# A change to a kernel

A Trainium2 kernel in Tile for eight cores. Each change is traced through the code before it is run; then its result is given, and at the end why.

## The inputs

From the reference program:

~~~python
D_MODEL = 2048
BATCH = 1
SEQ = 256
DEPTH = 1
CHUNK = 64
NORM_EPS = 1e-6
GDN_HEADS = 8
GDN_HEAD_DIM = 128
GDN_WIDTH = GDN_HEADS * GDN_HEAD_DIM
GDN_CONV = 4
ATT_HEADS = 8
ATT_HEAD_DIM = 128
ATT_WIDTH = ATT_HEADS * ATT_HEAD_DIM
ATT_LEFT_CHUNKS = 8
BAND = (ATT_LEFT_CHUNKS + 1) * CHUNK
REL_MAX = 256
REL_SIZE = REL_MAX + CHUNK
D_FF = 5504
IN_SPLIT = (GDN_WIDTH, GDN_WIDTH, GDN_WIDTH, GDN_WIDTH, GDN_HEADS, GDN_HEADS,
            ATT_WIDTH, ATT_WIDTH, ATT_WIDTH, D_MODEL, D_MODEL)
IN_WIDTH = sum(IN_SPLIT)
kernel_name = "hybrid_gdn_chunkattn_macaron_block"
_drawn_inputs = setup_float32
def setup_float32(seed: int = 0) -> dict:
    key = jax.random.key(0)
    ks = jax.random.split(key, 24)
    f32 = jnp.float32
    L = DEPTH
    nrm = lambda k, shape, fan_in: jax.random.normal(k, shape, f32) * (fan_in ** -0.5)
    gain = lambda k, shape: 1.0 + 0.02 * jax.random.normal(k, shape, f32)
    dt = jnp.exp(jax.random.uniform(ks[8], (L, GDN_HEADS), f32, math.log(1e-3), math.log(1e-1)))
    return {
        "x": jax.random.normal(ks[0], (BATCH, SEQ, D_MODEL), f32),
        "ffn1_norm": gain(ks[1], (L, D_MODEL)),
        "ffn1_w_gate": nrm(ks[2], (L, D_MODEL, D_FF), D_MODEL),
        "ffn1_w_up": nrm(ks[3], (L, D_MODEL, D_FF), D_MODEL),
        "ffn1_w_down": nrm(ks[4], (L, D_FF, D_MODEL), D_FF),
        "mix_norm": gain(ks[5], (L, D_MODEL)),
        "w_in": nrm(ks[6], (L, D_MODEL, IN_WIDTH), D_MODEL),
        "gdn_conv": nrm(ks[7], (L, GDN_CONV, 3 * GDN_WIDTH), GDN_CONV),
        "gdn_A_log": jnp.log(jax.random.uniform(ks[9], (L, GDN_HEADS), f32, 1.0, 16.0)),
        "gdn_dt_bias": dt + jnp.log(-jnp.expm1(-dt)),
        "gdn_out_norm": gain(ks[10], (L, GDN_HEAD_DIM)),
        "att_q_norm": gain(ks[11], (L, ATT_HEAD_DIM)),
        "att_k_norm": gain(ks[12], (L, ATT_HEAD_DIM)),
        "att_rel_bias": 0.1 * jax.random.normal(ks[13], (L, ATT_HEADS, REL_SIZE), f32),
        "w_branch_gdn": nrm(ks[14], (L, GDN_WIDTH, D_MODEL), GDN_WIDTH),
        "w_branch_att": nrm(ks[15], (L, ATT_WIDTH, D_MODEL), ATT_WIDTH),
        "w_out": nrm(ks[16], (L, D_MODEL, D_MODEL), D_MODEL),
        "ffn2_norm": gain(ks[17], (L, D_MODEL)),
        "ffn2_w_gate": nrm(ks[18], (L, D_MODEL, D_FF), D_MODEL),
        "ffn2_w_up": nrm(ks[19], (L, D_MODEL, D_FF), D_MODEL),
        "ffn2_w_down": nrm(ks[20], (L, D_FF, D_MODEL), D_FF),
    }
def setup_float32(seed=0):
    import zlib
    import numpy as np
    out = dict(_drawn_inputs(seed))
    spreads = {}
    factors = {'ffn1_norm': 5.903,
     'mix_norm': 5.132,
     'gdn_out_norm': 8.0,
     'att_q_norm': 8.0,
     'att_k_norm': 8.0,
     'att_rel_bias': 29.238,
     'ffn2_norm': 22.304}
    for name, (base, spread) in spreads.items():
        noise = np.random.default_rng([zlib.crc32(name.encode()), seed]).standard_normal(out[name].shape)
        drawn = base * np.exp(spread * noise) if base else spread * noise
        out[name] = __import__('jax').numpy.asarray(drawn.astype(out[name].dtype))
    for name, factor in factors.items():
        out[name] = (out[name] * factor).astype(out[name].dtype)
    return out
def setup_inputs():
    return {k: jnp.asarray(v).astype(jnp.bfloat16) for k, v in setup_float32(0).items()}
~~~

## The kernel

This version passes the check below. Parts that the changes do not touch are left out, as marked.

~~~python
import numpy as np
import concourse.bass as bass
from concourse import mybir
F32 = mybir.dt.float32
BF = mybir.dt.bfloat16
H16 = mybir.dt.float16
ACT = mybir.ActivationFunctionType
OP = mybir.AluOpType
AX = mybir.AxisListType
ALL = ("core_a", "core_b", "hbm")
T = 256
EPS = 1e-6
NF = 5
TAIL = 48
def input_shard_spec():
    col = (None, None, ALL)
    return {
        "ffn1_w_gate": col, "ffn1_w_up": col, "ffn1_w_down": col,
        "ffn2_w_gate": col, "ffn2_w_up": col, "ffn2_w_down": col,
        "w_branch_gdn": col, "w_branch_att": col, "w_out": col,
        "mix_norm": (None, ALL), "ffn2_norm": (None, ALL),
        "gdn_A_log": (None, ALL), "gdn_dt_bias": (None, ALL),
        "att_rel_bias": (None, ALL, None),
    }
def _tables():
    sel = np.zeros((8, 128, 2), np.float32)
    for p in range(8):
        for r in range(8):
            sel[p, r * 16 + p, 0] = 1
            sel[p, r * 16 + 8 + p, 1] = 1
    return sel
def kernel(tc, ins, outs):
    nc = tc.nc
    PE, DVE, SC, GP, SP = nc.tensor, nc.vector, nc.scalar, nc.gpsimd, nc.sync
    G = [list(range(8))]
# ... lines 36 to 40 left out
    with contextlib.ExitStack() as es:
        sb = es.enter_context(tc.sbuf_pool(name="sb", bufs=1))
        ps = es.enter_context(tc.psum_pool(name="ps", bufs=1))
        def S(shape, dt, name, tag=None, bufs=None):
            kw = {}
            if tag:
                kw["tag"] = tag
            if bufs:
                kw["bufs"] = bufs
            return sb.tile(shape, dt, name=name, **kw)
        cnt = [0]
        def acc():
            cnt[0] += 1
            return ps.tile([128, 2, T], F32, name=f"acc{cnt[0]}", tag="acc", bufs=4)
        def misc(shape=(128, 512), dt=F32):
            cnt[0] += 1
            return ps.tile(list(shape), dt, name=f"misc{cnt[0]}", tag="misc", bufs=3)
        def att(shape=(128, 512), dt=F32):
            cnt[0] += 1
            return ps.tile(list(shape), dt, name=f"att{cnt[0]}", tag="att", bufs=1)
        C = {"order": False}
        def pe(i):
            if C["order"]:
                dep(i, C.get("pe"), False)
                C["pe"] = i
            return i
        def mm(o, l, r, start, stop):
            return pe(PE.matmul(o, l, r, start=start, stop=stop))
        def mma(o, l, r, start, stop):
            return pe(PE.matmul(o, l, r, start=start, stop=stop, skip_group_check=True))
        def tr(o, i, ident):
            return pe(PE.transpose(o, i, ident))
        def dep(ins, on, sync=True):
            if on is not None:
                tc.add_manual_dep(ins.ins, on.ins.name, mybir.DependencyInfo(
                    mybir.DependencyClass.Sync if sync else mybir.DependencyClass.NoSync,
                    mybir.DependencyReason.DATA), reason="order")
        flight = []
        def load(dst, src, kb, on=None, window=2048, **kw):
            i = SP.dma_start(out=dst, in_=src, **kw)
            dep(i, on)
            tot = kb
            for j_, k_ in reversed(flight):
                if tot + k_ > window:
                    dep(i, j_)
                    break
                tot += k_
            flight.append((i, kb))
            return i
# ... lines 90 to 99 left out
        MC = [(0, 384), (384, 304)]
        def load_gu(pre, i, nm, on=None, split=4, window=2048):
            o, n = MC[i]
            w = S([128, 16, n], BF, f"{pre}{nm}{i}", tag=f"w{nm}{i}")
            k = 16 // split
            parts = []
            for q in range(split):
                parts.append(lambda q=q: load(w[:, q * k:(q + 1) * k, :], ins[f"{pre}_w_{nm}"][0, q * k * 128:(q + 1) * k * 128, o:o + n]
                                              .rearrange("(k p) c -> p k c", p=128), 4 * n // split, on, window))
            return w, parts
        def issue(parts):
            for f in parts:
                f()
        def load_d(pre, p, on=None, window=2048):
            v = ins[f"{pre}_w_down"][0].rearrange("(r f) c -> f r c", r=8)
            n = 128 if p < NF else TAIL
            w = S([n, 8, 256], BF, f"{pre}dn{p}", tag=f"wdn{p}")
            load(w[:], v[p * 128:p * 128 + n], 512, on, window)
            return w
        K = {}
        def consts():
            SP.dma_start(out=nrow[0:2, :], in_=ins["mix_norm"][0, :].rearrange("(k p) -> k p", p=128))
            SP.dma_start(out=nrow[2:4, :], in_=ins["ffn2_norm"][0, :].rearrange("(k p) -> k p", p=128))
            for i, n in enumerate(("att_q_norm", "att_k_norm", "gdn_out_norm")):
                SP.dma_start(out=nrow[4 + i:5 + i, :], in_=ins[n][0:1, :])
            xo = S([128, 2, 256], BF, "xo")
            SP.dma_start(out=xo[:], in_=ins["x"][0, :, bass.ds(pid * 256, 256)].rearrange("(t p) c -> p t c", p=128))
            sel = S([128, 2], F32, "sel")
            SP.dma_start(out=sel[:], in_=sel_d[bass.ds(pid * 128, 128), :])
            alog = S([128, 1], BF, "alog")
            SP.dma_start(out=alog[:], in_=bass.AP(ins["gdn_A_log"], 0, [[0, 128], [1, 1]]), allow_slow_non_contiguous=True)
            dtb = S([128, 1], BF, "dtb")
            SP.dma_start(out=dtb[:], in_=bass.AP(ins["gdn_dt_bias"], 0, [[0, 128], [1, 1]]), allow_slow_non_contiguous=True)
            cwr = S([12, 128], BF, "cwr")
            for i in range(3):
                SP.dma_start(out=cwr[i * 4:i * 4 + 4, :], in_=ins["gdn_conv"][0, :, bass.ds(pid * 128 + i * 1024, 128)])
            rel = ins["att_rel_bias"]
            Ha = S([128, 128], BF, "Ha")
            Hb = S([128, 128], BF, "Hb")
            GP.memset(Ha[:], -1e30)
            SP.dma_start(out=Ha[0:64, 64:128], in_=bass.AP(rel, 0, [[1, 64], [1, 64]]))
            SP.dma_start(out=Ha[64:128, :], in_=bass.AP(rel, 0, [[1, 64], [1, 128]]))
            SP.dma_start(out=Hb[:], in_=bass.AP(rel, 64, [[1, 128], [1, 128]]))
            wab = S([128, 2, 16], BF, "wab")
            SP.dma_start(out=wab[:], in_=ins["w_in"][0][bass.ds(pid * 256, 256), 4096:4112].rearrange("(k p) c -> p k c", p=128))
            K.update(xo=xo, sel=sel, alog=alog, dtb=dtb, cwr=cwr, Ha=Ha, Hb=Hb, wab=wab)
        wg1, wu1 = [], []
        for i in range(2):
            g_, gp_ = load_gu("ffn1", i, "gate", None, 4, 6144)
            u_, up_ = load_gu("ffn1", i, "up", None, 4, 6144)
            wg1.append(g_)
            wu1.append(u_)
            for x_, y_ in zip(gp_, up_):
                issue([x_, y_])
        consts()
        wd1 = [load_d("ffn1", p, None, 1536) for p in range(6)]
        win = ins["w_in"][0]
        segs = {"gq": 0, "gk": 1024, "gv": 2048, "gz": 3072, "aq": 4112, "ak": 5136, "av": 6160}
        wi = {}
        xo, sel, alog, dtb, cwr, Ha, Hb, wab = [K[n] for n in ("xo", "sel", "alog", "dtb", "cwr", "Ha", "Hb", "wab")]
        def load_seg(n, on=None, half=None):
            if n not in wi:
                wi[n] = S([128, 16, 128], BF, "wi_" + n, tag="wi_" + n)
            ks = slice(0, 16) if half is None else slice(half * 8, half * 8 + 8)
            load(wi[n][:, ks, :], win[ks.start * 128:ks.stop * 128, bass.ds(pid * 128 + segs[n], 128)]
                 .rearrange("(k p) c -> p k c", p=128), 1024 if half is None else 512, on)
        def load_gate(n, o, on=None):
            w = S([128, 16, 256], BF, "wi_" + n)
            load(w[:], win[:, bass.ds(pid * 256 + o, 256)].rearrange("(k p) c -> p k c", p=128), 1024, on)
            wi[n] = w
        wbr = {}
        def load_br(n, on=None):
            if not wbr:
                C["wbr"] = S([128, 2, 8, 256], BF, "wbr", tag="wx")
            w = C["wbr"][:, len(wbr)]
            load(w, ins["w_branch_" + n][0].rearrange("(h p) c -> p h c", p=128), 512, on)
            wbr[n] = w
# ... lines 177 to 192 left out
        onesb = S([128, 128], BF, "onesb")
        GP.memset(onesb[:], 1.0)
        onesf = S([128, 128], F32, "onesf")
# ... lines 196 to 198 left out
        LN = lambda o, i, scale=1.0: sact(out=o, in_=i, func=ACT.Ln, bias=epsc[:], scale=scale)
        def rs(o, i, scale, tmp):
            LN(tmp, i, scale)
            return sact(out=o, in_=tmp, func=ACT.Exp, scale=-0.5)
        def sigmoid(v, src):
            sact(out=v, in_=src, func=ACT.Exp, scale=-1.0)
            sact(out=v, in_=v, func=ACT.Ln, bias=onesf[:, 0:1])
            sact(out=v, in_=v, func=ACT.Exp, scale=-1.0)
        tab = {"pre": None}
        def table(name, after=None):
            i = SC.preload_act_table_set(name)
            dep(i, after, False)
            tab["pre"] = i
        def sact(**kw):
            i = SC.activation(**kw)
            dep(i, tab["pre"], False)
            return i
        tn = ["L128", "L64", "U64", "L32", "U32", "Ld", "Ud", "caus", "J"]
        masks = S([128, len(tn), 128], BF, "masks")
        M = {n: masks[:, i, :] for i, n in enumerate(tn)}
        def make_masks():
            def asel(v, pattern, op, base, cm):
                GP.affine_select(out=v, in_=v, pattern=pattern, compare_op=op, fill=0.0, base=base, channel_multiplier=cm)
# ... lines 222 to 249 left out
        DVE.tensor_copy(out=n1f[:], in_=pn[:])
        wt = S([128, 16, 112], BF, "wt")
        GP.memset(wt[:, :, 48:64], 0.0)
        hT = S([128, 16, T], BF, "hT", tag="big8a")
# ... lines 254 to 268 left out
        for t in range(2):
            dep(sact(out=junk[:], in_=xt[t], func=ACT.Square, accum_out=ssq0[:, t:t + 1]), lastev, False)
        def bcast_row(colap, dst):
            p = misc()
            for t in range(2):
                mm(p[:, t * 128:(t + 1) * 128], colap[:, t:t + 1].to_broadcast([128, 128]), idf, start=True, stop=True)
            DVE.tensor_copy(out=dst, in_=p[:, 0:256])
# ... lines 276 to 280 left out
        table("silu_and_others", last_exp)
        def ffn_up(pre, wg, wu, rhs_of, halves, rbc, cc, recvs, acts, after=None, mid=None):
            for gi_, ms in enumerate(((0, 1, 2), (3, 4, 5))):
                banks = {m: acc() for m in ms}
                started = set()
                def part(m, h, kts):
                    cs = slice(0, T) if h is None else slice(h * 128, (h + 1) * 128)
                    for kt in kts:
                        st = m not in started
                        started.add(m)
                        r = rhs_of(kt, h)
                        c = (m - ms[0]) * 128
                        if m < 5:
                            mma(banks[m][:, 0, cs], wg[gi_][:, kt, c:c + 128], r, st, kt == 15)
                            C["part"] = mma(banks[m][:, 1, cs], wu[gi_][:, kt, c:c + 128], r, False, kt == 15)
                        else:
                            mma(banks[m][0:112, 0, cs], wt[:, kt, :], r, st, kt == 15)
                if gi_ == 1:
                    for q in range(4):
                        qs = slice(q * 4, q * 4 + 4)
                        DVE.tensor_copy(out=wt[:, qs, 0:48], in_=wg[1][:, qs, 256:304])
                        DVE.tensor_copy(out=wt[:, qs, 64:112], in_=wu[1][:, qs, 256:304])
                    hs = [None]
                else:
                    hs = halves
                if pre == "f1":
                    for q in range(4):
                        for m in (ms if gi_ == 0 else (3, 4)):
                            part(m, None, range(q * 4, q * 4 + 4))
                    if gi_ == 1:
                        part(5, None, range(16))
                else:
                    for h in hs:
                        for m in ms:
                            part(m, h, range(16))
                        if h == 0:
                            mid(C["part"])
                for m in ms:
                    n = 128 if m < 5 else TAIL
                    g = S([n, T], F32, pre + f"g{m}", tag="ffg", bufs=2)
                    u = S([n, T], F32, pre + f"u{m}", tag="ffu", bufs=2)
                    a = S([n, T], BF, pre + f"a{m}", tag=f"ffa{m}")
                    gp = banks[m][0:n, 0, :]
                    up, rb = (banks[m][:, 1, :], rbc) if m < 5 else (banks[m][64:112, 0, :], rbc[64:112])
                    DVE.tensor_tensor(out=g[:], in0=gp, in1=rbc[0:n], op=OP.mult)
                    C["silu"] = sact(out=g[:], in_=g[:], func=ACT.Silu)
                    DVE.tensor_tensor(out=u[:], in0=up, in1=rb, op=OP.mult)
                    fin_ = DVE.tensor_tensor(out=a[:], in0=g[:], in1=u[:], op=OP.mult)
                    inc = cc.remote_dma_broadcast_einops(acts[m][:], a[:], remote_sem=recvs[m],
                                                         repeat="R p f -> S p R f")
                    cc.wait_inc(recvs[m], inc, acquire=[acts[m][:]])
                    if after:
                        after(m, fin_)
        def act_tiles(pre):
            return [S([128 if m < 5 else TAIL, 8, T], BF, f"{pre}act{m}", tag=f"act{m}") for m in range(6)]
        acts1 = act_tiles("f1")
        st1 = S([8, T], F32, "st1")
        abg = S([128, T], F32, "abg", tag="abg")
        oatt_all = S([128, 8, T], BF, "oatt_all", tag="of0")
        ogdn_all = S([128, 2, 8, 128], BF, "ogdn_all", tag="of1")
# ... lines 341 to 344 left out
        def coll(shared, n):
            with tc.collective(replica_groups=G, shared_outs=[s_[:] for s_ in shared], sems=n) as cc:
                C["cc"], C["s"] = cc, list(cc.sems)
                yield cc
        def send(dst, src, pat="R p f -> S p R f"):
            s = C["s"].pop()
            d = dst if isinstance(dst, bass.AP) else dst[:]
            inc = C["cc"].remote_dma_broadcast_einops(d, src if isinstance(src, bass.AP) else src[:], remote_sem=s, repeat=pat)
            C["cc"].wait_inc(s, inc, acquire=[d])
        wg2, wu2, wd2 = [None] * 2, [None] * 2, [None] * 6
        with coll(shared, 13) as cc:
            recvs = [C["s"].pop() for _ in range(6)]
            def after1(m, on):
                if m == 5:
                    load_seg("gk", on)
            ffn_up("f1", wg1, wu1, lambda kt, h: hT[:, kt, :], [None], rbc1, cc, recvs, acts1, after1)
            table("natural_log_exp_and_others", C["silu"])
            pn = misc((128, 7), BF)
# ... lines 363 to 387 left out
            def residual_send(pre, yb, coef, base, normf, xall, st, with_ab=None, after=None):
                xT = base
                wc = S([128, 2], F32, pre + "wc")
                DVE.tensor_scalar(out=wc[:], in0=normf, scalar1=coef, scalar2=None, op0=OP.mult)
                xw = [S([128, T], F32, pre + f"xw{j}", tag="ffg", bufs=2) for j in range(2)]
                for j in range(2):
                    DVE.tensor_scalar(out=xw[j][:], in0=base[:, j, :], scalar1=normf[:, j:j + 1], scalar2=None,
                                      op0=OP.mult)
                pay = [S([128, T], BF, pre + f"pay{j}", tag=f"pay{j}") for j in range(2)]
                sq = S([128, 2, T], BF, pre + "sq", tag="sq")
                sp_ps = misc()
                if with_ab is not None:
                    ab_ps = misc()
                for j in range(2):
                    pi = DVE.scalar_tensor_tensor(out=pay[j][:], in0=yb[j][:, 0, :], scalar=wc[:, j:j + 1],
                                                  in1=xw[j][:], op0=OP.mult, op1=OP.add)
                    send(xall[j], pay[j])
                    if j == 0:
                        load_seg("gq", pi, 0)
                    DVE.scalar_tensor_tensor(out=xT[:, j, :], in0=yb[j][:, 0, :], scalar=coef, in1=base[:, j, :],
                                             op0=OP.mult, op1=OP.add)
                    sact(out=sq[:, j, :], in_=xT[:, j, :], func=ACT.Square)
                    mma(sp_ps[:, 0:256], onesb[:], sq[:, j, :], j == 0, j == 1)
                    if with_ab is not None:
                        mma(ab_ps[0:16, 0:256], with_ab[:, j, :], pay[j][:], j == 0, j == 1)
                ss = S([1, T], F32, pre + "ss", tag="ss")
                DVE.tensor_copy(out=ss[:], in_=sp_ps[0:1, 0:256])
                send(st, ss, "R p f -> S (R p) f")
                if with_ab is not None:
                    abp = S([16, T], F32, pre + "abp")
                    pi = DVE.tensor_copy(out=abp[:], in_=ab_ps[0:16, 0:256])
                    send(abg, abp, "R p f -> S (R p) f")
                if after:
                    after(1, pi)
                return xT
            def stats(pre, st, rbc, on):
                p = misc()
                for t in range(2):
                    C["st"] = mm(p[:, t:t + 1], st[:, t * 128:(t + 1) * 128], onesf[0:8, 0:1], start=True, stop=True)
                    dep(C["st"], on, False)
                tm = S([128, 2], F32, pre + "tm")
                rc = S([128, 2], F32, pre + "rc")
                C["exp"] = rs(rc[:], p[:, 0:2], 1.0 / 2048, tm[:])
                bcast_row(rc, rbc)
                return rc
            def after_x1(j, on):
                load_seg("gq", on, 1)
                load_seg("gv")
                load_seg("aq")
            x1T = residual_send("x1", yb, 0.5, xoT, nmixf, x1all, st1, wab, after_x1)
            for n in ("ak", "av", "gz"):
                load_seg(n)
            load_gate("ga", 9232)
            load_gate("gg", 7184)
            wo = S([128, 16, 256], BF, "wo")
            load_br("att")
            load_br("gdn")
            load(wo[:], ins["w_out"][0].rearrange("(k p) c -> p k c", p=128), 1024)
# ... lines 446 to 452 left out
            H = [slice(0, 128), slice(128, 256)]
            def first(bank):
                st = bank.name not in opened
                opened.add(bank.name)
                return st
            def proj(bank, h, w, j, rs_=range(8)):
                for r in rs_:
                    mma(bank[:, h, :], w[:, 2 * r + j, :], x1all[j][:, r, :], first(bank), j == 1 and r == 7)
            def projv(bank, h, w, j, t):
                for r in range(8):
                    mma(bank[:, h, H[t]], x1all[j][:, r, H[t]], w[:, 2 * r + j, :], first(bank), j == 1 and r == 7)
            units, done = [], set()
            def unit(name, size, fn):
                units.append((name, size, fn))
            def fill(n):
                while n > 0 and units:
                    name, size, fn = units.pop(0)
                    fn()
                    done.add(name)
                    n -= size
            def need(name):
                while name not in done:
                    assert units, name
                    fill(1)
            B = {}
            def bank(n):
                if n not in B:
                    B[n] = acc()
                return B[n]
            def proj_units(n, bn, h):
                for j in range(2):
                    for x in range(2):
                        unit(f"{n}{j}{x}", 4, lambda j=j, x=x: proj(bank(bn), h, wi[n], j, range(4 * x, 4 * x + 4)))
            AR = {}
            dsz = {F32: 4, BF: 2, H16: 2}
            def arena(name, tag, nbytes):
                AR[name] = [S([128, nbytes // 2], BF, "ar_" + name, tag=tag), 0, nbytes]
            def V(name, dt, *shape):
                if name not in AR:
                    arena(name, "wi_" + name, 4096)
                t_, o, cap = AR[name]
                n = int(np.prod(shape))
                nb = n * dsz[dt]
                assert o + nb <= cap, (name, o, nb, cap)
                AR[name][1] = o + nb
                v = t_[:, o // 2:(o + nb) // 2]
                if dt is not BF:
                    v = v.bitcast(dt)
                if len(shape) == 2:
                    v = v.rearrange("p (a b) -> p a b", b=shape[1])
                elif len(shape) == 3:
                    v = v.rearrange("p (a b c) -> p a b c", b=shape[1], c=shape[2])
                return v
            T_ = {}
            def att_norm():
                aqk = V("gq", F32, 2, 256)
                DVE.tensor_tensor(out=aqk, in0=B["C"][:], in1=rbc2[:].unsqueeze(1).to_broadcast([128, 2, T]), op=OP.mult)
                asq = V("gv", BF, 512)
                sact(out=asq, in_=aqk.rearrange("p s t -> p (s t)"), func=ACT.Square)
                T_.update(aqk=aqk, asq=asq)
# ... lines 513 to 526 left out
            def att_v():
                vtok = S([128, 2, 128], H16, "vtok", tag="ffa3")
                for t in range(2):
                    DVE.tensor_scalar(out=vtok[:, t, :], in0=B["D"][:, 0, H[t]], scalar1=rc2[:, t:t + 1],
                                      scalar2=None, op0=OP.mult)
                T_["vtok"] = vtok
# ... lines 533 to 552 left out
            def att_tr():
                pt = att((128, 3, 128), H16)
                for i, (qt, kb) in enumerate(((0, 0), (1, 0), (1, 1))):
                    tr(pt[:, i, :], T_["prb"][qt][:, H[kb]], idh)
                PT = S([128, 3, 128], H16, "PT")
                DVE.tensor_copy(out=PT[:], in_=pt[:])
                T_["PT"] = PT
            def att_out():
                vtok, PT = T_["vtok"], T_["PT"]
                p = att()
                mma(p[:, 0:128], vtok[:, 0, :], PT[:, 0, :], True, True)
                mma(p[:, 128:256], vtok[:, 0, :], PT[:, 1, :], False, False)
                mma(p[:, 128:256], vtok[:, 1, :], PT[:, 2, :], False, True)
                oatt = S([128, T], BF, "oatt", tag="ffa0")
                DVE.tensor_copy(out=oatt[:], in_=p[:, 0:256])
                send(oatt_all, oatt)
            def z_gate():
                zf = V("gv", F32, 256)
                DVE.tensor_tensor(out=zf, in0=B["D"][:, 1, :], in1=rbc2[:], op=OP.mult)
                ze = V("gv", F32, 256)
                sigmoid(ze, zf)
                DVE.scalar_tensor_tensor(out=zf, in0=zf, scalar=nf[:, 6:7], in1=ze, op0=OP.mult, op1=OP.mult)
                T_["zf"] = zf
            def gate_mm(h, n, c, j):
                b = bank(f"G{h}")[:].rearrange("p a (b t) -> p (a b) t", t=128)
                s = {"ga": 0, "gg": 2}[n] + c
                for r in range(8):
                    mma(b[:, s, :], wi[n][:, 2 * r + j, c * 128:c * 128 + 128], x1all[j][:, r, H[h]], first(bank(f"G{h}")),
                        j == 1 and r == 7)
            gates = {}
            def gate_fin(h):
                s_ = V("aq", F32, 4, 128)
                DVE.tensor_tensor(out=s_, in0=B[f"G{h}"][:].rearrange("p a (b t) -> p (a b) t", t=128),
                                  in1=rbc2[:, H[h]].unsqueeze(1).to_broadcast([128, 4, 128]), op=OP.mult)
                sigmoid(s_, s_)
                gates[h] = s_
            def gate_units(h):
                for n in ("ga", "gg"):
                    for c in range(2):
                        for j in range(2):
                            unit(f"{n}{h}{c}{j}", 4, lambda n=n, c=c, j=j: gate_mm(h, n, c, j))
                unit(f"gates{h}", 0, lambda: gate_fin(h))
            proj_units("gq", "A", 0)
            proj_units("gv", "B", 0)
            proj_units("aq", "C", 0)
            proj_units("ak", "C", 1)
            unit("A1", 0, att_norm)
            for j in range(2):
                for t in range(2):
                    unit(f"av{j}{t}", 4, lambda j=j, t=t: projv(bank("D"), 0, wi["av"], j, t))
                    if (j, t) == (0, 1):
                        unit("A2", 2, att_norm2)
            unit("A3", 0, att_v)
            proj_units("gz", "D", 1)
            units.insert(-2, ("A4", 3, att_scores))
            unit("z", 0, z_gate)
            gate_units(0)
            k_ = [u[0] for u in units].index("ga010")
            units.insert(k_, ("A5", 2, att_tr))
            k_ = [u[0] for u in units].index("gg000")
            units.insert(k_, ("A6", 2, att_out))
            bA = bank("A")
            for j in range(2):
                proj(bA, 1, wi["gk"], j)
            bank("B")
            rbc2 = S([128, T], F32, "rbc2")
            rc2 = stats("s1", st1, rbc2[:], None)
            for i in range(6):
                arena(f"s{i}", f"act{i}", 4096)
            arena("big", "big8a", 8192)
# ... lines 623 to 631 left out
            def conv_in(n):
                s, b, h = src[n]
                DVE.tensor_tensor(out=xp[:, s, 4:4 + T], in0=B[b][:, h, :], in1=rbc2[:], op=OP.mult)
            def conv(n):
                s = src[n][0]
                cps[n] = misc()
                o = cps[n][:, 0:256]
                for k in range(4):
                    mma(o, dg[:, s * 4 + k, :], xp[:, s, k + 1:k + 1 + T], k == 0, k == 3)
            def silu(n):
                o = cps[n][:, 0:256]
                e = V("big", F32, 256)
                sigmoid(e, o)
                y[n] = V("s3", H16, 256)
                DVE.tensor_tensor(out=y[n], in0=e, in1=o, op=OP.mult)
            qk = {}
            sqs = bscf[:, 784:784 + 512]
            def l2sq(n):
                sq_ = sqs[:, 0:256] if n == "k" else sqs[:, 256:512]
                sact(out=sq_, in_=y[n], func=ACT.Square)
                return sq_
            def l2n(n, sq_):
                p = misc()
                mm(p[:, 0:256], onesb[:], sq_, start=True, stop=True)
                rn = V("big", F32, 256)
                LN(rn, p[:, 0:256])
                if n == "q":
                    sact(out=rn, in_=rn, func=ACT.Exp, scale=-0.5, bias=lnq[:])
                else:
                    sact(out=rn, in_=rn, func=ACT.Exp, scale=-0.5)
                qk[n] = V("s3", H16, 256)
                DVE.tensor_tensor(out=qk[n], in0=y[n], in1=rn, op=OP.mult)
# ... lines 664 to 689 left out
            U = U_t[:]
# ... lines 691 to 705 left out
            E = V("s0", H16, 2, 128)
# ... lines 707 to 729 left out
            PW = [V("s4", H16, 2, 2, 128) for _ in range(2)]
            XX = [V("s4", H16, 2, 2, 128) for _ in range(2)]
# ... lines 732 to 742 left out
            def lm(n):
                for o, a_ in (("L", eL), ("U", eT)):
                    if n + o == "128U":
                        continue
                    EM[o + n] = V("s1" if n != "64" else "s0", H16, 2, 128)
                    GP.tensor_tensor(out=EM[o + n], in0=a_, in1=bc2(M[o + n]), op=OP.mult)
                    Lm[o + n] = V("s5", H16, 2, 128)
                    GP.tensor_tensor(out=Lm[o + n], in0=kks, in1=EM[o + n], op=OP.mult)
            def prod(lev, lhs, rhs):
                p = misc()
                pv = p[:].rearrange("p (s t i) -> p s t i", s=2, t=2)
                for sd in range(2):
                    for t in range(2):
                        mm(pv[:, sd, t], lhs[:, 1 - sd, t], rhs[:, sd, t], start=True, stop=True)
                return pv
            def power(lev):
                pv = prod(lev, PW[lev % 2], PW[lev % 2])
                for sd in range(2):
                    SC.copy(out=PW[(lev + 1) % 2][:, sd], in_=pv[:, sd])
            def accum(lev):
                pv = prod(lev, PW[lev % 2], XX[(lev + 1) % 2])
                DVE.tensor_tensor(out=XX[lev % 2], in0=pv, in1=XX[(lev + 1) % 2], op=OP.add)
            fill(4)
            power(0)
            lm("32")
            fill(4)
            conv("v")
            power(1)
            accum(1)
            silu("v")
            fill(4)
            l2n("q", sq_)
            qT = qk["q"]
            power(2)
            accum(2)
            fill(4)
            accum(3)
            lm("64")
            lm("128")
            cT = V("s2", H16, 2, 128)
            GP.tensor_tensor(out=cT, in0=E, in1=bc2(M["caus"]), op=OP.mult)
            eG1 = V("s0", H16, 128)
# ... lines 785 to 788 left out
            beG = S([128, 1], F32, "beG")
            sact(out=beG[:], in_=Gc[:, 1:2], func=ACT.Exp)
            DVE.tensor_tensor(out=beG[:], in0=beG[:], in1=beta[:, 1:2], op=OP.mult)
            fill(4)
            Tm, Tt = XX[1][:, 0], XX[1][:, 1]
            AqT = None
            for n in ("32", "64", "128"):
                last = n == "128"
                X = V("big", H16, 2, 128)
# ... lines 798 to 802 left out
                if not last:
                    Y = V("big", H16, 2, 128)
                    p2 = misc()
                    pv2 = p2[:, 0:256].rearrange("p (t i) -> p t i", t=2)
                    for t in range(2):
                        mm(pv2[:, t], Lm["U" + n][:, t, :], Tm[:, t, :], start=True, stop=True)
                    sact(out=Y, in_=pv2, func=ACT.Copy, scale=-1.0)
                fill(4)
                nT = V("s3", H16, 2, 128)
                p = misc()
                pv = p[:, 0:256].rearrange("p (t i) -> p t i", t=2)
                for t in range(2):
                    mma(pv[:, t], idh, Tt[:, t, :], t == 0, False)
                for t in range(2):
                    mma(pv[:, t], Tm[:, t, :], X[:, t, :], False, True)
                DVE.tensor_copy(out=nT, in_=pv)
                if not last:
# ... lines 820 to 822 left out
                    for t in range(2):
                        mma(pv2[:, t], idh, Tm[:, t, :], t == 0, False)
                    for t in range(2):
                        mma(pv2[:, t], Tt[:, t, :], Y[:, t, :], False, True)
                    SC.copy(out=nM, in_=pv2)
                    Tm = nM
                Tt = nT
                fill(4)
                if n == "32":
                    p = misc((128, 512), H16)
                    for t in range(2):
# ... lines 834 to 852 left out
            p0 = misc()
            mm(p0[:, 0:128], Tt[:, 0, :], vb0, start=True, stop=True)
            uw1 = V("s2", H16, 2, 128)
            p1 = misc()
            mm(p1[:, 0:256], Tt[:, 1, :], vk1, start=True, stop=True)
            DVE.tensor_copy(out=u0, in_=p0[:, 0:128])
            SC.copy(out=uw1, in_=p1[:, 0:256].rearrange("p (t i) -> p t i", t=2))
            fill(4)
            S1 = V("s5", H16, 128)
            p0 = misc()
            mm(p0[:, 0:128], kdec0, u0, start=True, stop=True)
            po = [misc(), None]
            mma(po[0][:, 0:128], u0, AqT[:, 0, :], True, True)
            HT = V("s5", H16, 128)
            p1 = misc()
# ... lines 868 to 876 left out
            def gdn_out(h):
                sact(out=osq[:, H[h]], in_=po[h][:, 0:128], func=ACT.Square)
                DVE.tensor_tensor(out=oz[:, H[h]], in0=po[h][:, 0:128], in1=zf[:, H[h]], op=OP.mult)
            def gdn_out2(h):
                pn2 = misc()
                mm(pn2[:, 0:128], onesb[:], osq[:, H[h]], start=True, stop=True)
                rs(orn[:, H[h]], pn2[:, 0:128], 1.0 / 128, orn[:, H[h]])
                DVE.tensor_tensor(out=og[h][:], in0=oz[:, H[h]], in1=orn[:, H[h]], op=OP.mult)
                send(ogdn_all[:, h], og[h])
            gdn_out(0)
            fill(4)
            po[1] = misc()
            mma(po[1][:, 0:128], uw1[:, 0, :], AqT[:, 1, :], True, False)
            mma(po[1][:, 0:128], S1, HT, False, True)
            gdn_out2(0)
            gdn_out(1)
            fill(4)
            gdn_out2(1)
            need("gates0")
        mall = S([128, 2, 8, 2, 128], BF, "mall", tag="wgate1")
        x1w = [S([128, T], F32, f"x1w{j}", tag="ffg", bufs=2) for j in range(2)]
        for j in range(2):
            GP.tensor_scalar(out=x1w[j][:], in0=x1T[:, j, :], scalar1=nf2f[:, j:j + 1], scalar2=None, op0=OP.mult)
        mg = [S([128, 2, 128], BF, f"mg{h}", tag=f"mgfo{h}") for h in range(2)]
        def br(h, n):
            b = bank(f"P{h}")
            bv = b[:].rearrange("p a (b t) -> p (a b) t", t=128)
            o = 0 if n == "att" else 2
            for j in range(2):
                for r in range(8):
                    mma(bv[:, o + j, :], wbr[n][:, r, j * 128:(j + 1) * 128],
                        oatt_all[:, r, H[h]] if n == "att" else ogdn_all[:, h, r, :], first(b), r == 7)
            t_ = V("ak", F32, 2, 128)
            DVE.tensor_tensor(out=t_, in0=bv[:, o:o + 2, :], in1=gates[h][:, o:o + 2, :], op=OP.mult)
            return t_
        with coll([mall], 2) as cc:
            gate_units(1)
            t1 = [None, None]
            need("ga110")
            t1[0] = br(0, "att")
            need("gg100")
            t2 = br(0, "gdn")
            mgi = DVE.tensor_tensor(out=mg[0][:], in0=t2, in1=t1[0], op=OP.add)
            send(mall[:, 0].rearrange("p r j t -> p r (j t)"), mg[0][:].rearrange("p j t -> p (j t)"))
            need("gates1")
            t1[1] = br(1, "att")
            t2 = br(1, "gdn")
            mgi = DVE.tensor_tensor(out=mg[1][:], in0=t2, in1=t1[1], op=OP.add)
            send(mall[:, 1].rearrange("p r j t -> p r (j t)"), mg[1][:].rearrange("p j t -> p (j t)"))
        for p in range(2):
            wd2[p] = load_d("ffn2", p, mgi, 800)
        x2all = S([128, 2, 8, 2, 128], BF, "x2all", tag="xa")
        st2 = S([8, 2, 128], F32, "st2", tag="abg")
        x2T = x1T
        rbc3 = S([128, T], F32, "rbc3", tag="rbc13")
        sqh = []
        with coll([x2all, st2], 4) as cc:
# ... lines 934 to 949 left out
            for h in range(2):
# ... lines 951 to 955 left out
                send(st2[:, h, :], ss, "R p f -> S (R p) f")
            g1, g1p = load_gu("ffn2", 1, "gate", pi, 4, 1200)
            u1, u1p = load_gu("ffn2", 1, "up", pi, 4, 1200)
            wg2[1], wu2[1] = g1, u1
            for i in range(4):
                g1p[i]()
                u1p[i]()
            for p in range(2, 6):
                wd2[p] = load_d("ffn2", p, None, 1536)
        C["order"] = False
        acts2 = act_tiles("f2")
        fin = [S([128, 8, 256], BF, f"fin{t}", tag=f"of{t}") for t in range(2)]
        with tc.collective(replica_groups=G, shared_outs=[s[:] for s in acts2 + fin], sems=8) as cc:
            sems = list(cc.sems)
            recvs = [sems.pop() for _ in range(6)]
            def rhs2(kt, h):
                return x2all[:, :, kt // 2, kt % 2, :] if h is None else x2all[:, h, kt // 2, kt % 2, :]
            def mid(on):
                stats("s2", st2[:].rearrange("r h t -> r (h t)"), rbc3[:], on)
                table("silu_and_others", C["exp"])
            ffn_up("f2", wg2, wu2, rhs2, [0, 1], rbc3, cc, recvs, acts2, None, mid)
            x2k = S([128, 2, 2, 128], F32, "x2k", tag="wi_gk")
            p = misc()
# ... lines 979 to 997 left out
~~~

## The check

Each version is built for the chip and then run in the instruction-level simulator with its race detector on. The run must end, and the outputs must be finite and agree with the reference within bounds. A version can fail by a data race, a semaphore race, a deadlock, NaN or inf, wrong values, a read of memory that it has not written, or a refusal by the build. The simulator fills memory that was never written with NaN and refuses most reads of bytes that still belong to an earlier tile. Tile gives a tile its slot at its first write; tiles of one tag take their slots in the order in which the code first writes them, while other ready work may be reordered; a deadlock over slots is found when the kernel is built. The race detector takes semaphore waits and drains, with what follows from them, as order. Queue order serves between TensorE's matmuls and transposes, except in the row-tile case below; on another engine it does not order a compute instruction's write after an earlier compute instruction's read, whatever the distance. It also counts as data races, when nothing orders them, two engines on one PSUM bank and 32-partition quadrant, reads included; two matmuls from different row tiles of one tiling mode into one bank and quadrant; and two Pool instructions in which different Q7 cores both read or both write the same 16 partitions, the cores being counted from each operand's start partition. A wait on an engine's compute instruction covers its earlier compute instructions. Most reads of SBUF or PSUM bytes last written under another tensor's name are refused, padding included.

## Change 1, to the kernel above

~~~diff
--- before.py
+++ after.py
@@ -152,7 +152,7 @@
             for x_, y_ in zip(gp_, up_):
                 issue([x_, y_])
         consts()
-        wd1 = [load_d("ffn1", p, None, 1536) for p in range(6)]
+        wd1 = [load_d("ffn1", p, None, 1536) if p < 3 else None for p in range(6)]
         win = ins["w_in"][0]
         segs = {"gq": 0, "gk": 1024, "gv": 2048, "gz": 3072, "aq": 4112, "ak": 5136, "av": 6160}
         wi = {}
@@ -160,9 +160,9 @@
         def load_seg(n, on=None, half=None):
             if n not in wi:
                 wi[n] = S([128, 16, 128], BF, "wi_" + n, tag="wi_" + n)
-            ks = slice(0, 16) if half is None else slice(half * 8, half * 8 + 8)
+            ks = slice(0, 16) if half is None else slice(half * 4, half * 4 + 4)
             load(wi[n][:, ks, :], win[ks.start * 128:ks.stop * 128, bass.ds(pid * 128 + segs[n], 128)]
-                 .rearrange("(k p) c -> p k c", p=128), 1024 if half is None else 512, on)
+                 .rearrange("(k p) c -> p k c", p=128), 1024 if half is None else 256, on)
         def load_gate(n, o, on=None):
             w = S([128, 16, 256], BF, "wi_" + n)
             load(w[:], win[:, bass.ds(pid * 256 + o, 256)].rearrange("(k p) c -> p k c", p=128), 1024, on)
@@ -355,8 +355,12 @@
         with coll(shared, 13) as cc:
             recvs = [C["s"].pop() for _ in range(6)]
             def after1(m, on):
+                if m >= 3:
+                    wd1[m] = load_d("ffn1", m, on, 2048)
                 if m == 5:
-                    load_seg("gk", on)
+                    load_seg("gk")
+                    load_seg("gq", None, 0)
+                    load_seg("gq", None, 1)
             ffn_up("f1", wg1, wu1, lambda kt, h: hT[:, kt, :], [None], rbc1, cc, recvs, acts1, after1)
             table("natural_log_exp_and_others", C["silu"])
             pn = misc((128, 7), BF)
@@ -403,7 +407,7 @@
                                                   in1=xw[j][:], op0=OP.mult, op1=OP.add)
                     send(xall[j], pay[j])
                     if j == 0:
-                        load_seg("gq", pi, 0)
+                        load_seg("gq", pi, 2)
                     DVE.scalar_tensor_tensor(out=xT[:, j, :], in0=yb[j][:, 0, :], scalar=coef, in1=base[:, j, :],
                                              op0=OP.mult, op1=OP.add)
                     sact(out=sq[:, j, :], in_=xT[:, j, :], func=ACT.Square)
@@ -420,20 +424,26 @@
                 if after:
                     after(1, pi)
                 return xT
-            def stats(pre, st, rbc, on):
+            def stats(st, rbc, on):
+                p = misc()
+                dep(mm(p[:, 0:256], onesf[0:8, :], st, start=True, stop=True), on, False)
+                C["exp"] = rs(rbc, p[:, 0:256], 1.0 / 2048, rbc)
+            def stats_col(pre, st):
                 p = misc()
                 for t in range(2):
-                    C["st"] = mm(p[:, t:t + 1], st[:, t * 128:(t + 1) * 128], onesf[0:8, 0:1], start=True, stop=True)
-                    dep(C["st"], on, False)
+                    mm(p[:, t:t + 1], st[:, t * 128:(t + 1) * 128], onesf[0:8, 0:1], start=True, stop=True)
                 tm = S([128, 2], F32, pre + "tm")
                 rc = S([128, 2], F32, pre + "rc")
-                C["exp"] = rs(rc[:], p[:, 0:2], 1.0 / 2048, tm[:])
-                bcast_row(rc, rbc)
+                rs(rc[:], p[:, 0:2], 1.0 / 2048, tm[:])
                 return rc
             def after_x1(j, on):
-                load_seg("gq", on, 1)
+                load_seg("gq", on, 3)
                 load_seg("gv")
                 load_seg("aq")
+            def keep_warm(n):
+                p = att()
+                for _ in range(n):
+                    mm(p[:, 0:256], onesb[:], masks[:, 0:2, :], start=True, stop=True)
             x1T = residual_send("x1", yb, 0.5, xoT, nmixf, x1all, st1, wab, after_x1)
             for n in ("ak", "av", "gz"):
                 load_seg(n)
@@ -568,7 +578,7 @@
                 send(oatt_all, oatt)
             def z_gate():
                 zf = V("gv", F32, 256)
-                DVE.tensor_tensor(out=zf, in0=B["D"][:, 1, :], in1=rbc2[:], op=OP.mult)
+                DVE.tensor_tensor(out=zf, in0=B["B"][:, 1, :], in1=rbc2[:], op=OP.mult)
                 ze = V("gv", F32, 256)
                 sigmoid(ze, zf)
                 DVE.scalar_tensor_tensor(out=zf, in0=zf, scalar=nf[:, 6:7], in1=ze, op0=OP.mult, op1=OP.mult)
@@ -580,18 +590,19 @@
                     mma(b[:, s, :], wi[n][:, 2 * r + j, c * 128:c * 128 + 128], x1all[j][:, r, H[h]], first(bank(f"G{h}")),
                         j == 1 and r == 7)
             gates = {}
-            def gate_fin(h):
-                s_ = V("aq", F32, 4, 128)
-                DVE.tensor_tensor(out=s_, in0=B[f"G{h}"][:].rearrange("p a (b t) -> p (a b) t", t=128),
-                                  in1=rbc2[:, H[h]].unsqueeze(1).to_broadcast([128, 4, 128]), op=OP.mult)
+            def gate_fin(n, h):
+                s_ = V("aq", F32, 2, 128)
+                o = 0 if n == "ga" else 1
+                DVE.tensor_tensor(out=s_, in0=B[f"G{h}"][:, o, :].rearrange("p (b t) -> p b t", t=128),
+                                  in1=rbc2[:, H[h]].unsqueeze(1).to_broadcast([128, 2, 128]), op=OP.mult)
                 sigmoid(s_, s_)
-                gates[h] = s_
+                gates[n, h] = s_
             def gate_units(h):
                 for n in ("ga", "gg"):
                     for c in range(2):
                         for j in range(2):
                             unit(f"{n}{h}{c}{j}", 4, lambda n=n, c=c, j=j: gate_mm(h, n, c, j))
-                unit(f"gates{h}", 0, lambda: gate_fin(h))
+                    unit(f"{n}{h}", 0, lambda n=n: gate_fin(n, h))
             proj_units("gq", "A", 0)
             proj_units("gv", "B", 0)
             proj_units("aq", "C", 0)
@@ -603,7 +614,7 @@
                     if (j, t) == (0, 1):
                         unit("A2", 2, att_norm2)
             unit("A3", 0, att_v)
-            proj_units("gz", "D", 1)
+            proj_units("gz", "B", 1)
             units.insert(-2, ("A4", 3, att_scores))
             unit("z", 0, z_gate)
             gate_units(0)
@@ -611,12 +622,14 @@
             units.insert(k_, ("A5", 2, att_tr))
             k_ = [u[0] for u in units].index("gg000")
             units.insert(k_, ("A6", 2, att_out))
+            keep_warm(10)
             bA = bank("A")
             for j in range(2):
                 proj(bA, 1, wi["gk"], j)
             bank("B")
             rbc2 = S([128, T], F32, "rbc2")
-            rc2 = stats("s1", st1, rbc2[:], None)
+            stats(st1[:], rbc2[:], None)
+            rc2 = stats_col("s1", st1)
             for i in range(6):
                 arena(f"s{i}", f"act{i}", 4096)
             arena("big", "big8a", 8192)
@@ -762,20 +775,20 @@
             def accum(lev):
                 pv = prod(lev, PW[lev % 2], XX[(lev + 1) % 2])
                 DVE.tensor_tensor(out=XX[lev % 2], in0=pv, in1=XX[(lev + 1) % 2], op=OP.add)
-            fill(4)
+            fill(6)
             power(0)
             lm("32")
-            fill(4)
+            fill(6)
             conv("v")
             power(1)
             accum(1)
             silu("v")
-            fill(4)
+            fill(6)
             l2n("q", sq_)
             qT = qk["q"]
             power(2)
             accum(2)
-            fill(4)
+            fill(6)
             accum(3)
             lm("64")
             lm("128")
@@ -789,7 +802,7 @@
             beG = S([128, 1], F32, "beG")
             sact(out=beG[:], in_=Gc[:, 1:2], func=ACT.Exp)
             DVE.tensor_tensor(out=beG[:], in0=beG[:], in1=beta[:, 1:2], op=OP.mult)
-            fill(4)
+            fill(6)
             Tm, Tt = XX[1][:, 0], XX[1][:, 1]
             AqT = None
             for n in ("32", "64", "128"):
@@ -807,7 +820,7 @@
                     for t in range(2):
                         mm(pv2[:, t], Lm["U" + n][:, t, :], Tm[:, t, :], start=True, stop=True)
                     sact(out=Y, in_=pv2, func=ACT.Copy, scale=-1.0)
-                fill(4)
+                fill(6)
                 nT = V("s3", H16, 2, 128)
                 p = misc()
                 pv = p[:, 0:256].rearrange("p (t i) -> p t i", t=2)
@@ -827,7 +840,7 @@
                     SC.copy(out=nM, in_=pv2)
                     Tm = nM
                 Tt = nT
-                fill(4)
+                fill(6)
                 if n == "32":
                     p = misc((128, 512), H16)
                     for t in range(2):
@@ -857,7 +870,7 @@
             mm(p1[:, 0:256], Tt[:, 1, :], vk1, start=True, stop=True)
             DVE.tensor_copy(out=u0, in_=p0[:, 0:128])
             SC.copy(out=uw1, in_=p1[:, 0:256].rearrange("p (t i) -> p t i", t=2))
-            fill(4)
+            fill(6)
             S1 = V("s5", H16, 128)
             p0 = misc()
             mm(p0[:, 0:128], kdec0, u0, start=True, stop=True)
@@ -884,47 +897,51 @@
                 DVE.tensor_tensor(out=og[h][:], in0=oz[:, H[h]], in1=orn[:, H[h]], op=OP.mult)
                 send(ogdn_all[:, h], og[h])
             gdn_out(0)
-            fill(4)
+            fill(6)
             po[1] = misc()
             mma(po[1][:, 0:128], uw1[:, 0, :], AqT[:, 1, :], True, False)
             mma(po[1][:, 0:128], S1, HT, False, True)
             gdn_out2(0)
             gdn_out(1)
-            fill(4)
+            fill(6)
             gdn_out2(1)
-            need("gates0")
+            need("gg0")
         mall = S([128, 2, 8, 2, 128], BF, "mall", tag="wgate1")
         x1w = [S([128, T], F32, f"x1w{j}", tag="ffg", bufs=2) for j in range(2)]
         for j in range(2):
             GP.tensor_scalar(out=x1w[j][:], in0=x1T[:, j, :], scalar1=nf2f[:, j:j + 1], scalar2=None, op0=OP.mult)
         mg = [S([128, 2, 128], BF, f"mg{h}", tag=f"mgfo{h}") for h in range(2)]
-        def br(h, n):
-            b = bank(f"P{h}")
-            bv = b[:].rearrange("p a (b t) -> p (a b) t", t=128)
-            o = 0 if n == "att" else 2
+        def br_att():
+            b = acc()
             for j in range(2):
                 for r in range(8):
-                    mma(bv[:, o + j, :], wbr[n][:, r, j * 128:(j + 1) * 128],
-                        oatt_all[:, r, H[h]] if n == "att" else ogdn_all[:, h, r, :], first(b), r == 7)
+                    mma(b[:, j, :], wbr["att"][:, r, j * 128:(j + 1) * 128], oatt_all[:, r, :], first(b), r == 7)
+            return b
+        def br_gdn(h):
+            b = acc()
+            bv = b[:, :, 0:128]
+            for j in range(2):
+                for r in range(8):
+                    mma(bv[:, j, :], wbr["gdn"][:, r, j * 128:(j + 1) * 128], ogdn_all[:, h, r, :], first(b), r == 7)
             t_ = V("ak", F32, 2, 128)
-            DVE.tensor_tensor(out=t_, in0=bv[:, o:o + 2, :], in1=gates[h][:, o:o + 2, :], op=OP.mult)
-            return t_
+            DVE.tensor_tensor(out=t_, in0=bv, in1=gates["gg", h], op=OP.mult)
+            i = DVE.tensor_tensor(out=mg[h][:], in0=t_, in1=t1[h], op=OP.add)
+            send(mall[:, h].rearrange("p r j t -> p r (j t)"), mg[h][:].rearrange("p j t -> p (j t)"))
+            return i
+        t1 = [None, None]
+        def att_gated(h):
+            t1[h] = V("ak", F32, 2, 128)
+            DVE.tensor_tensor(out=t1[h], in0=ba[:, :, H[h]], in1=gates["ga", h], op=OP.mult)
         with coll([mall], 2) as cc:
             gate_units(1)
-            t1 = [None, None]
-            need("ga110")
-            t1[0] = br(0, "att")
-            need("gg100")
-            t2 = br(0, "gdn")
-            mgi = DVE.tensor_tensor(out=mg[0][:], in0=t2, in1=t1[0], op=OP.add)
-            send(mall[:, 0].rearrange("p r j t -> p r (j t)"), mg[0][:].rearrange("p j t -> p (j t)"))
-            need("gates1")
-            t1[1] = br(1, "att")
-            t2 = br(1, "gdn")
-            mgi = DVE.tensor_tensor(out=mg[1][:], in0=t2, in1=t1[1], op=OP.add)
-            send(mall[:, 1].rearrange("p r j t -> p r (j t)"), mg[1][:].rearrange("p j t -> p (j t)"))
-        for p in range(2):
-            wd2[p] = load_d("ffn2", p, mgi, 800)
+            need("ga1")
+            ba = br_att()
+            att_gated(0)
+            br_gdn(0)
+            need("gg1")
+            att_gated(1)
+            mgi = br_gdn(1)
+            keep_warm(8)
         x2all = S([128, 2, 8, 2, 128], BF, "x2all", tag="xa")
         st2 = S([8, 2, 128], F32, "st2", tag="abg")
         x2T = x1T
@@ -960,7 +977,7 @@
             for i in range(4):
                 g1p[i]()
                 u1p[i]()
-            for p in range(2, 6):
+            for p in range(6):
                 wd2[p] = load_d("ffn2", p, None, 1536)
         C["order"] = False
         acts2 = act_tiles("f2")
@@ -971,7 +988,7 @@
             def rhs2(kt, h):
                 return x2all[:, :, kt // 2, kt % 2, :] if h is None else x2all[:, h, kt // 2, kt % 2, :]
             def mid(on):
-                stats("s2", st2[:].rearrange("r h t -> r (h t)"), rbc3[:], on)
+                stats(st2[:].rearrange("r h t -> r (h t)"), rbc3[:], on)
                 table("silu_and_others", C["exp"])
             ffn_up("f2", wg2, wu2, rhs2, [0, 1], rbc3, cc, recvs, acts2, None, mid)
             x2k = S([128, 2, 2, 128], F32, "x2k", tag="wi_gk")
~~~

### Trace

1. Hunks in order.
 - `wd1` now loads p 0 to 2 up front. `load_seg` halves become quarters of 4 k-tiles.
 - `after1` loads `wd1[3..5]` (tags `wdn3` to `wdn5`), then `gk` and `gq` quarters 0 and 1. `residual_send` loads quarter 2 and `after_x1` quarter 3.
 - `stats` becomes a broadcasting matmul with `rs` in place, and `stats_col` makes the column form. `keep_warm` is new (tag `att`).
 - `gz` moves from bank D half 1 to bank B half 1, and `z_gate` follows.
 - `gate_fin` is split by gate into 1024-byte pieces of arena `aq`.
 - `fill(4)` becomes `fill(6)`. `need("gates0")` becomes `need("gg0")`.
 - `br` splits into `br_att`, `br_gdn` and `att_gated`, on plain `acc()` tiles.
 - The `wd2[0..1]` loads move behind the ffn2 gate and up loads.

2. Is every part of `wi["gq"]` written? The slices are half 0: 0:4, 1: 4:8, 2: 8:12, 3: 12:16. All four calls occur before the first `gq` unit. `gk`, `gv` and the others pass `half=None`, which gives 0:16. The tile is made once under the `n not in wi` test, so all parts carry one name. Closed.

3. Does `wd1[m]` exist at its use, and can its wait close a cycle? `after1` runs for m = 3, 4, 5 inside `ffn_up`, ahead of the down projection (left out), so the list is full by then. Each load waits on `fin_` of block m. That needs `wg1`/`wu1`, issued on SP before `consts()`, and the window deps point only to earlier DMAs. The first `wdn3` tile has no earlier holder. `gk` losing its `on` removes only a delay, since its tile is new too. No cycle.

4. `stats`: the stationary operand is `onesf[0:8, :]`, [8,128] F32. The moving operand is `st`, [8,256] F32, and the output is [128,256] F32, inside one bank. Each row is the sum over the eight ranks, so every partition gets the broadcast directly. `rs(rbc, p, 1/2048, rbc)` gives Ln and then Exp in place on ScalarE. The Trainium skill treats a same-engine read after write as needing a semaphore; Tile tracks it, and `rs(orn[:, H[h]], ..., orn[:, H[h]])` has the same form. The callers pass `st1[:]` and a [8,256] view of `st2`; `stats_col` slices the tile `st1`. `C["exp"]` is set before `table("silu_and_others", C["exp"])` in `mid`. `C["st"]` is no longer set, and no printed line reads it. `bcast_row` stays for the earlier norm.

5. `keep_warm`: `p = att()` is one F32 bank. Each matmul starts afresh over columns 0 to 255, with `masks[:, 0:2, :]` (256 BF columns) as the moving operand. A [128,2,128] moving operand against a 256-column output also appears through `rhs2`. Does an unread tile hold the single `att` slot? Its accessors are only the matmuls, so it is released when they finish, before `att_scores` or `att_tr` need the slot. The second call, with 8, comes after `att_out`, whose tile DVE has copied out. The total is 4 + 3 + 1 = 8 banks, unchanged.

6. Are `masks` written before the first `keep_warm(10)`? The body of `make_masks` is partly left out and its call lies in left-out lines. The first warm call stands after the definitions of the unit functions, well past the table setup, so many left-out places precede it. The printed lines show no call after it. This stays open, and no finding rests on it.

7. Bank B. `acc` is [128,2,256] F32, 2048 bytes, one bank. The first `gv` matmul passes `first(bank)` True and clears the written-bits of the whole bank. Later `gz` matmuls at `bank[:, 1, :]` pass False, find clear bits and overwrite, then add. No second start clears `gv`'s partial sums. `conv_in("v")` reads half 0 on DVE, and Tile serialises that against a PE write to the same bank. Bank D now has only `av`, whose own first matmul starts it. Whether a left-out line uses B half 1 cannot be read, but the printed lines do not.

8. Slots of `acc`: A, B, C and D hold all four. G0's first write is `ga000`, after unit `z`. B now lives until `z_gate`, but D is finished at `att_v` and C at `att_norm`, both earlier in the list. So G0 does not need B, and here its first matmul waits on no later PE instruction. Later G1, `ba` and the two `br_gdn` tiles want four slots at most. G0 is read by `gate_fin` for gg before `need("gg0")` returns, and A to D are done. No cycle.

9. Unit order. `units.insert` finds `ga010` and `gg000` exactly; the new names `ga0`, `gg0`, `ga1`, `gg1` do not collide. The tail runs ga000, ga001, A5, ga010, ga011, ga0, A6, gg000 to gg011, gg0. `fill(6)` pops size 4 (2 left) and then another 4. `fill(1)` inside `need("ga1")` pops ga1 (size 0) and then also gg100, which writes G1 slot 2 and is harmless. `need("gg1")` drains the rest.

10. Does faster filling hold `misc` slots? At each `fill` the live results made on printed lines are already consumed: `power` copies, `accum` adds, `Y` is taken before its `fill(6)`, and `gdn_out(0)` reads `po[0]` before the fill after it. Three buffers stay enough on the printed lines.

11. Arenas. `aq`: 4 × (2·128·4) = 4096 bytes, equal to the cap, as 2 × 2048 was. `ak`: two `t1` and two `t_`, 4 × 1024 = 4096. The assert `o + nb <= cap` holds.

12. Gate reads. ga occupies slots 0 and 1, which is `[:, 0, :]`; gg occupies 2 and 3, `[:, 1, :]`. `gate_fin("ga")` reads after `ga011`, when its sums are complete. Later gg matmuls do not start the bank again, and their bits are clear, so they overwrite. The DVE read and the following PE write share a bank and are serialised.

13. Branches. `br_att` sums eight ranks over all 256 tokens into `b[:, j, :]`, with one start in the bank; j = 1 overwrites clear bits. `ba[:, :, H[h]]` is [128,2,128], matching `gates["ga", h]` with c = j. `br_gdn(h)` uses columns 0:128 of both halves, times `gates["gg", h]`, plus `t1[h]`. `att_gated(0)` precedes `br_gdn(0)`, and `att_gated(1)` precedes `br_gdn(1)`. Each DVE instruction has at most one PSUM operand. Two sends use the two semaphores of `coll([mall], 2)`. `mgi` is still an instruction.

14. `wd2[0..1]`: tags `wdn0` and `wdn1` wait for the earlier tiles of those tags, read long before. All six are filled before the f2 collective. The dropped `on=mgi` was a pacing edge.

15. Weighing: no certain fault was found. The riskiest new access is `keep_warm` reading `masks`, whose write is not visible. Next is `gz` in bank B, closed by `first(bank)` clearing the whole bank once and by `z_gate` reading `B["B"][:, 1, :]`. The forecast is a pass.

Verdict before the run: it passes the check (chance of passing: 80 in 100).

### Result

The version passed the check.

## Why change 1 passed

A near version deadlocked:

~~~text
concourse.bass_interp.DeadlockException: Deadlock detected!
Tile ar_big_792 (needed by I-814, InstActivation from kernel.py::213) is waiting for a slot of tag 'big8a' of pool 'sb' (bufs=1); all of that tag's slots are held by hT_218.
If the tiles on a line above must be live at the same time, raise bufs= for their tag or give some of them another tag.
Core 0, ins I-815, InstActivation from kernel.py::213 deadlocked waiting for instruction I-814, InstActivation from kernel.py::213 to complete in instruction I-815
Core 0, ins I-816, InstActivation from kernel.py::213 deadlocked waiting for instruction I-815, InstActivation from kernel.py::213 to complete in instruction I-816
[cut]
~~~

From that version to this one:

~~~diff
--- before.py
+++ after.py
@@ -444,5 +444,5 @@
                 p = att()
                 for _ in range(n):
-                    mm(p[:, 0:256], onesb[:], hT[:, 0, :], start=True, stop=True)
+                    mm(p[:, 0:256], onesb[:], masks[:, 0:2, :], start=True, stop=True)
             x1T = residual_send("x1", yb, 0.5, xoT, nmixf, x1all, st1, wab, after_x1)
             for n in ("ak", "av", "gz"):
~~~

The riskiest addition is `keep_warm`, and the operand of `mm(p[:, 0:256], onesb[:], masks[:, 0:2, :], start=True, stop=True)` keeps it right. `masks` is allocated as `S([128, len(tn), 128], BF, "masks")` with no shared tag, so a late read holds back no other tile.

The near version read `hT[:, 0, :]` there. `hT` has `tag="big8a"`, and so does `arena("big", "big8a", 8192)`; the message gives that tag `bufs=1`. A slot is freed only after every reader of its tile. The second call, `keep_warm(8)`, is written after `br_gdn(1)`, far behind the first writes to the arena, so `hT` would have to outlive them. While `C["order"]` is true, `pe` ties each matmul to the one written before it; the line that sets it is left out, but `C["order"] = False` comes only later. So those matmuls follow PE work that needs results computed in the arena, such as `l2n`, which closes the cycle.

The message says so: `ar_big_792` waits for `big8a`, "held by hT_218". The waiting I-814 and its followers I-815 and I-816 are likely the three activations of `sigmoid(e, o)` in `silu`, whose `e` is `V("big", F32, 256)`. The message does not name the late reader. The one line that differs puts it in `keep_warm`, and `keep_warm(10)` stands before the arena is made, which leaves `keep_warm(8)`. The build stops there, so nothing reaches a chip.

The trace in hindsight. The forecast was right. Steps 5, 6 and 15 picked the right place, `keep_warm` reading `masks`, but asked only who holds the `att` slot and who writes `masks`. How long a late read keeps its operand's slot was not asked, and the near version breaks exactly there. Rechecked: 4 + 3 + 1 = 8 banks, 4 × 1024 = 4096 bytes in `aq` and in `ak`, the four `gq` quarters, and the order of the gate units. Step 6 was left open on the unseen `make_masks` call; the pass settles that `masks` is written before it is read. Steps 3, 7, 8, 10 and 14 leaned partly on left-out lines, and the pass bears out their conclusions in the simulator.

To carry over. When a change adds a late read of an old tile, even for a dummy matmul, check whether that tile's tag has one slot and whether a later tile of the tag must be written before the new read can run.
